# Prompt index scores and prompt attention logits: even and odd heads given separate PSUM tiles, with the softmax buffer and its transposes re-indexed to match

A Trainium2 kernel in Tile, reviewed for correctness before it was run.

## The reference

~~~python
import functools
import jax, jax.numpy as jnp
from jax import lax
import numpy as np
D_MODEL = 1024
BATCH = 1
SEQ = 256
DEPTH = 2
DEC_BATCH = 8
DEC_SEQ = 4
PAST_LEN = 256
PAGE_SIZE = 128
N_BRANCH = 4
POOL_GROUPS = 4
POOL_GROUP_W = 64
POOL_W = POOL_GROUPS * POOL_GROUP_W
POOL_WINDOWS = (2, 4, 8, 16)
POOL_STATE = 15
CONF_W = 256
CONF_K = 31
SCONV_W = 256
SCONV_K = 3
N_HEADS = 8
HEAD_DIM = 64
ATT_W = N_HEADS * HEAD_DIM
IDX_HEADS = 4
IDX_DIM = 64
TOPK_MAX = 256
Q_BLOCK = 128
ROPE_THETA = 10000.0
PE_DIM = 256
D_FF = ((8 * D_MODEL + 3 * 256 - 1) // (3 * 256)) * 256
ALPHA = (2 * DEPTH) ** 0.25
BETA = (8 * DEPTH) ** -0.25
LN_EPS = 1e-5
IN_SPLITS = (N_BRANCH * D_MODEL, POOL_W, 2 * CONF_W, 3 * SCONV_W, ATT_W, ATT_W, ATT_W,
             IDX_HEADS * IDX_DIM, IDX_DIM, IDX_HEADS)
IN_COLS = sum(IN_SPLITS)
kernel_name = 'hybrid_pool_conformer_shortconv_dsa_step'
def layer_norm(x, g, b):
    xf = x.astype(jnp.float32)
    mu = jnp.mean(xf, -1, keepdims=True)
    var = jnp.mean(jnp.square(xf - mu), -1, keepdims=True)
    return ((xf - mu) * lax.rsqrt(var + LN_EPS) * g + b).astype(x.dtype)
def split_cols(z):
    pts = np.cumsum(IN_SPLITS)[:-1].tolist()
    return jnp.split(z, pts, axis=-1)
def rope(x, pos):
    half = x.shape[-1] // 2
    inv = ROPE_THETA ** (-jnp.arange(half, dtype=jnp.float32) / half)
    ang = pos.astype(jnp.float32)[:, None] * inv[None, :]
    cos = jnp.cos(ang)[:, None, :]
    sin = jnp.sin(ang)[:, None, :]
    xf = x.astype(jnp.float32)
    x1, x2 = xf[..., :half], xf[..., half:]
    return jnp.concatenate([x1 * cos - x2 * sin, x2 * cos + x1 * sin], -1).astype(x.dtype)
def causal_dwconv(u, prefix, w):
    ext = jnp.concatenate([prefix.astype(u.dtype), u], axis=1)
    y = lax.conv_general_dilated(ext, w[:, None, :].astype(u.dtype), window_strides=(1,), padding='VALID',
                                 dimension_numbers=('NWC', 'WIO', 'NWC'), feature_group_count=u.shape[-1])
    return y, ext[:, ext.shape[1] - (w.shape[0] - 1):]
def pool_mixer(u, prefix, pos, mix_w, scale):
    n, t, _ = u.shape
    p = prefix.shape[1]
    ext = jnp.concatenate([prefix.astype(u.dtype), u], axis=1)
    extf = ext.astype(jnp.float32)
    cs = jnp.concatenate([jnp.zeros((n, 1, POOL_W), jnp.float32), jnp.cumsum(extf, axis=1)], axis=1)
    end = cs[:, p + 1:p + 1 + t]
    means = []
    for g, win in enumerate(POOL_WINDOWS):
        sl = slice(g * POOL_GROUP_W, (g + 1) * POOL_GROUP_W)
        cnt = jnp.minimum(win, pos + 1).astype(jnp.float32)[None, :, None]
        means.append((end[..., sl] - cs[:, p + 1 - win:p + 1 - win + t, sl]) / cnt)
    pooled = (jnp.concatenate(means, -1) - extf[:, p:]).astype(u.dtype)
    mixed = jnp.einsum('ntgc,gcd->ntgd', pooled.reshape(n, t, POOL_GROUPS, POOL_GROUP_W), mix_w)
    return mixed.reshape(n, t, POOL_W) * scale, ext[:, ext.shape[1] - POOL_STATE:]
def index_scores(qi, ki, wi):
    s = jnp.einsum('nqhd,nkd->nqhk', qi.astype(jnp.float32), ki.astype(jnp.float32)) * IDX_DIM ** -0.5
    return jnp.einsum('nqhk,nqh->nqk', jax.nn.relu(s), wi.astype(jnp.float32)) * IDX_HEADS ** -0.5
def sparse_attend(q, kg, vg, valid):
    logits = jnp.einsum('nqhd,nqkhd->nqhk', q, kg).astype(jnp.float32) * HEAD_DIM ** -0.5
    logits = jnp.where(valid[:, :, None, :], logits, -jnp.inf)
    probs = jax.nn.softmax(logits, axis=-1)
    return jnp.einsum('nqhk,nqkhd->nqhd', probs.astype(vg.dtype), vg)
def dsa_prompt(q, k, v, qi, ki, wi):
    n, s, h, d = q.shape
    nb = s // Q_BLOCK
    ktop = min(TOPK_MAX, s // 4)
    key_pos = jnp.arange(s)
    def to_blocks(a):
        return a.reshape((n, nb, Q_BLOCK) + a.shape[2:]).swapaxes(0, 1)
    def block(args):
        qb, qib, wib, posb = args
        sc = index_scores(qib, ki, wib)
        sc = jnp.where(key_pos[None, None, :] <= posb[None, :, None], sc, -jnp.inf)
        vals, idx = lax.top_k(sc, ktop)
        kg = jax.vmap(lambda a, i: a[i])(k, idx)
        vg = jax.vmap(lambda a, i: a[i])(v, idx)
        return sparse_attend(qb, kg, vg, jnp.isfinite(vals))
    out = lax.map(block, (to_blocks(q), to_blocks(qi), to_blocks(wi), key_pos.reshape(nb, Q_BLOCK)))
    return out.swapaxes(0, 1).reshape(n, s, h, d)
def dsa_sample(q, k, v, qi, ki, wi, layer, cache_k, cache_v, cache_kidx, page_table):
    n, t, h, d = q.shape
    past = page_table.shape[1] * PAGE_SIZE
    n_phys = cache_k.shape[1]
    ktop = min(TOPK_MAX, (past + t) // 4)
    row_ids = layer * n_phys * PAGE_SIZE + (page_table[:, :, None] * PAGE_SIZE
                                            + jnp.arange(PAGE_SIZE)[None, None, :]).reshape(n, past)
    ki_all = jnp.concatenate([cache_kidx.reshape(-1, IDX_DIM)[row_ids].astype(ki.dtype), ki], axis=1)
    sc = index_scores(qi, ki_all, wi)
    qpos = past + jnp.arange(t)
    sc = jnp.where(jnp.arange(past + t)[None, None, :] <= qpos[None, :, None], sc, -jnp.inf)
    vals, idx = lax.top_k(sc, ktop)
    from_past = (idx < past)[..., None, None]
    phys = jax.vmap(lambda r, i: r[i])(row_ids, jnp.clip(idx, 0, past - 1))
    new_i = jnp.clip(idx - past, 0, t - 1)
    kg = jnp.where(from_past, cache_k.reshape(-1, h, d)[phys].astype(k.dtype), jax.vmap(lambda a, i: a[i])(k, new_i))
    vg = jnp.where(from_past, cache_v.reshape(-1, h, d)[phys].astype(v.dtype), jax.vmap(lambda a, i: a[i])(v, new_i))
    return sparse_attend(q, kg, vg, jnp.isfinite(vals))
def trunk_layer(x, pe, pos0, st_pool, st_conf, st_sc, attend,
                w_in, pool_mix, pool_scale, conv_w, conv_b, conv_ln_g, conv_ln_b, sconv_w,
                w_br_pool, w_br_conv, w_br_sconv, w_br_attn, w_o, ln1_g, ln1_b,
                w_ffn_in, w_ffn_out, w_pe, w_pg, ln2_g, ln2_b):
    n, t, _ = x.shape
    pos = pos0 + jnp.arange(t)
    g_cols, u_pool, u_conf, u_sc, q, k, v, qi, ki, wi = split_cols(x @ w_in)
    a_out, new_pool = pool_mixer(u_pool, st_pool, pos, pool_mix, pool_scale)
    ga, gb = jnp.split(u_conf, 2, axis=-1)
    cv, new_conf = causal_dwconv(ga * jax.nn.sigmoid(gb), st_conf, conv_w)
    b_out = jax.nn.silu(layer_norm(cv + conv_b, conv_ln_g, conv_ln_b))
    sb, sc_, sh = jnp.split(u_sc, 3, axis=-1)
    cc, new_sc = causal_dwconv(sc_ * sh, st_sc, sconv_w)
    c_out = sb * cc
    q = rope(q.reshape(n, t, N_HEADS, HEAD_DIM), pos)
    k = rope(k.reshape(n, t, N_HEADS, HEAD_DIM), pos)
    v = v.reshape(n, t, N_HEADS, HEAD_DIM)
    qi = rope(qi.reshape(n, t, IDX_HEADS, IDX_DIM), pos)
    ki = rope(ki[:, :, None, :], pos)[:, :, 0]
    d_out = attend(q, k, v, qi, ki, wi).reshape(n, t, ATT_W)
    gates = jax.nn.sigmoid(g_cols.reshape(n, t, N_BRANCH, D_MODEL))
    merged = (gates[:, :, 0] * (a_out @ w_br_pool) + gates[:, :, 1] * (b_out @ w_br_conv)
              + gates[:, :, 2] * (c_out @ w_br_sconv) + gates[:, :, 3] * (d_out @ w_br_attn))
    x1 = layer_norm(ALPHA * x + merged @ w_o, ln1_g, ln1_b)
    hg, hu = jnp.split(x1 @ w_ffn_in, 2, axis=-1)
    r = ALPHA * x1 + (jax.nn.silu(hg) * hu) @ w_ffn_out
    r = r + (pe @ w_pe) * jax.nn.sigmoid(r @ w_pg)
    y = layer_norm(r, ln2_g, ln2_b)
    return y, (k, v, ki), (new_pool, new_conf, new_sc)
def setup_inputs(seed: int = 0) -> dict:
    key = jax.random.key(seed)
    ks = jax.random.split(key, 40)
    f32 = jnp.float32
    def nrm(i, shape, scale=1.0):
        return jax.random.normal(ks[i], shape, f32) * scale
    n_pages = PAST_LEN // PAGE_SIZE
    n_used = DEC_BATCH * n_pages
    n_phys = n_used + n_used // 4
    page_table = jax.random.permutation(ks[8], n_phys)[:n_used].reshape(DEC_BATCH, n_pages).astype(jnp.int32)
    return {
        'x_prompt': nrm(0, (BATCH, SEQ, D_MODEL)),
        'x_sample': nrm(1, (DEC_BATCH, DEC_SEQ, D_MODEL)),
        'cache_k': nrm(2, (DEPTH, n_phys, PAGE_SIZE, N_HEADS, HEAD_DIM)),
        'cache_v': nrm(3, (DEPTH, n_phys, PAGE_SIZE, N_HEADS, HEAD_DIM)),
        'cache_kidx': nrm(4, (DEPTH, n_phys, PAGE_SIZE, IDX_DIM)),
        'state_pool': nrm(5, (DEPTH, DEC_BATCH, POOL_STATE, POOL_W)),
        'state_conv': nrm(6, (DEPTH, DEC_BATCH, CONF_K - 1, CONF_W)),
        'state_sconv': nrm(7, (DEPTH, DEC_BATCH, SCONV_K - 1, SCONV_W)),
        'page_table': page_table,
        'p_prompt': nrm(9, (DEPTH, BATCH, SEQ, PE_DIM)),
        'p_sample': nrm(10, (DEPTH, DEC_BATCH, DEC_SEQ, PE_DIM)),
        'w_in': nrm(11, (DEPTH, D_MODEL, IN_COLS), D_MODEL ** -0.5),
        'pool_mix': nrm(12, (DEPTH, POOL_GROUPS, POOL_GROUP_W, POOL_GROUP_W), POOL_GROUP_W ** -0.5),
        'pool_scale': 1.0 + nrm(13, (DEPTH, POOL_W), 0.02),
        'conv_w': nrm(14, (DEPTH, CONF_K, CONF_W), CONF_K ** -0.5),
        'conv_b': nrm(15, (DEPTH, CONF_W), 0.02),
        'conv_ln_g': 1.0 + nrm(16, (DEPTH, CONF_W), 0.02),
        'conv_ln_b': nrm(17, (DEPTH, CONF_W), 0.02),
        'sconv_w': nrm(18, (DEPTH, SCONV_K, SCONV_W), SCONV_K ** -0.5),
        'w_br_pool': nrm(19, (DEPTH, POOL_W, D_MODEL), POOL_W ** -0.5 * BETA),
        'w_br_conv': nrm(20, (DEPTH, CONF_W, D_MODEL), CONF_W ** -0.5 * BETA),
        'w_br_sconv': nrm(21, (DEPTH, SCONV_W, D_MODEL), SCONV_W ** -0.5 * BETA),
        'w_br_attn': nrm(22, (DEPTH, ATT_W, D_MODEL), ATT_W ** -0.5 * BETA),
        'w_o': nrm(23, (DEPTH, D_MODEL, D_MODEL), D_MODEL ** -0.5 * BETA),
        'ln1_g': 1.0 + nrm(24, (DEPTH, D_MODEL), 0.02),
        'ln1_b': nrm(25, (DEPTH, D_MODEL), 0.02),
        'w_ffn_in': nrm(26, (DEPTH, D_MODEL, 2 * D_FF), D_MODEL ** -0.5),
        'w_ffn_out': nrm(27, (DEPTH, D_FF, D_MODEL), D_FF ** -0.5 * BETA),
        'w_pe': nrm(28, (DEPTH, PE_DIM, D_MODEL), PE_DIM ** -0.5 * BETA),
        'w_pg': nrm(29, (DEPTH, D_MODEL, D_MODEL), D_MODEL ** -0.5),
        'ln2_g': 1.0 + nrm(30, (DEPTH, D_MODEL), 0.02),
        'ln2_b': nrm(31, (DEPTH, D_MODEL), 0.02),
    }
def reference(x_prompt, x_sample, cache_k, cache_v, cache_kidx, state_pool, state_conv, state_sconv,
              page_table, p_prompt, p_sample,
              w_in, pool_mix, pool_scale, conv_w, conv_b, conv_ln_g, conv_ln_b, sconv_w,
              w_br_pool, w_br_conv, w_br_sconv, w_br_attn, w_o, ln1_g, ln1_b,
              w_ffn_in, w_ffn_out, w_pe, w_pg, ln2_g, ln2_b):
    past = page_table.shape[1] * PAGE_SIZE
    n_b = x_prompt.shape[0]
    dt = x_prompt.dtype
    zero_pool = jnp.zeros((n_b, POOL_STATE, POOL_W), dt)
    zero_conf = jnp.zeros((n_b, CONF_K - 1, CONF_W), dt)
    zero_sc = jnp.zeros((n_b, SCONV_K - 1, SCONV_W), dt)
    y_p, y_s = x_prompt, x_sample
    kp, vp, kip, ks_, vs, kis = [], [], [], [], [], []
    pool_p, pool_s, conf_p, conf_s, sc_p, sc_s = [], [], [], [], [], []
    for i in range(DEPTH):
        lw = (w_in[i], pool_mix[i], pool_scale[i], conv_w[i], conv_b[i], conv_ln_g[i], conv_ln_b[i], sconv_w[i],
              w_br_pool[i], w_br_conv[i], w_br_sconv[i], w_br_attn[i], w_o[i], ln1_g[i], ln1_b[i],
              w_ffn_in[i], w_ffn_out[i], w_pe[i], w_pg[i], ln2_g[i], ln2_b[i])
        y_p, kv_p, st_p = trunk_layer(y_p, p_prompt[i], 0, zero_pool, zero_conf, zero_sc, dsa_prompt, *lw)
        attend_s = functools.partial(dsa_sample, layer=i, cache_k=cache_k, cache_v=cache_v,
                                     cache_kidx=cache_kidx, page_table=page_table)
        y_s, kv_s, st_s = trunk_layer(y_s, p_sample[i], past, state_pool[i], state_conv[i], state_sconv[i],
                                      attend_s, *lw)
        kp.append(kv_p[0]); vp.append(kv_p[1]); kip.append(kv_p[2])
        ks_.append(kv_s[0]); vs.append(kv_s[1]); kis.append(kv_s[2])
        pool_p.append(st_p[0]); conf_p.append(st_p[1]); sc_p.append(st_p[2])
        pool_s.append(st_s[0]); conf_s.append(st_s[1]); sc_s.append(st_s[2])
    return (y_p, y_s,
            jnp.stack(kp), jnp.stack(vp), jnp.stack(kip),
            jnp.stack(ks_), jnp.stack(vs), jnp.stack(kis),
            jnp.stack(pool_p), jnp.stack(pool_s),
            jnp.stack(conf_p), jnp.stack(conf_s),
            jnp.stack(sc_p), jnp.stack(sc_s))
_drawn_inputs = setup_inputs
def setup_inputs(seed=0):
    import zlib
    import numpy as np
    out = dict(_drawn_inputs(seed))
    spreads = {}
    factors = {'cache_k': 8.814,
     'pool_scale': 88.399,
     'conv_b': 8.0,
     'conv_ln_g': 110.785,
     'conv_ln_b': 112.811,
     'cache_v': 3.127,
     'cache_kidx': 3.456,
     'state_sconv': 3.511,
     'w_br_attn': 3.103}
    for name, (base, spread) in spreads.items():
        noise = np.random.default_rng([zlib.crc32(name.encode()), seed]).standard_normal(out[name].shape)
        drawn = base * np.exp(spread * noise) if base else spread * noise
        out[name] = __import__('jax').numpy.asarray(drawn.astype(out[name].dtype))
    for name, factor in factors.items():
        out[name] = (out[name] * factor).astype(out[name].dtype)
    return out
~~~

## The kernel before

This version failed with a data race:

~~~text
PsumBankConflict: PSUM bank conflict (core 0): PE WRITE(ax_885) and the earlier PE WRITE(ax_885) both use PSUM bank 7, partitions 0-31, and nothing orders them: the earlier instruction is PE instruction #363 and engine PE is only synchronized with PE instructions through #288. PSUM collision: two Tensor Engine matmuls from different row tiles (stationary operands at SBUF partitions 0 and 64, tiling mode 64x128) write the same PSUM bank quadrant (partitions 0-127 and 0-127) without ordering. The PE array runs different row tiles of one tiling mode concurrently; on trn2 this is NRT error 1004 (PSUM_COLLISION) at 4 or more fp32 columns per matmul and silently wrong sums at 1-2 columns. Order the two with a semaphore wait, or put them on different banks. (neuron-cc's scheduler fences such pairs, in a pass concourse does not run; Tile serializes the accesses to each PSUM bank.)
Prior Instruction I-886 :  PE Matmult out=[dt.float32@ax_885_set:[[512, 128], [1, 128]]] in=[dt.float32@ki_314_set:[[288, 64], [1, 128]], dt.float32@qi_313_set:[[576, 64], [1, 128]]] start_tensor_calc=True stop_tensor_calc=True tile_size=(64, 128) tile_position=(0, 0) 
Current Instruction I-887 :  PE Matmult out=[dt.float32@ax_885_set+128:[[512, 128], [1, 128]]] in=[dt.float32@ki_314_set+18432:[[288, 64], [1, 128]], dt.float32@qi_313_set+36864:[[576, 64], [1, 128]]] start_tensor_calc=True stop_tensor_calc=True tile_size=(64, 128) tile_position=(64, 0) 
~~~

~~~python
import math
from contextlib import ExitStack
import numpy as np
import concourse.bass as bass
import concourse.tile as tile
from concourse import mybir
from concourse.bass import ds
F32 = mybir.dt.float32
F32R = mybir.dt.float32r
I32 = mybir.dt.int32
AF = mybir.ActivationFunctionType
OP = mybir.AluOpType
AX = mybir.AxisListType
L = 2
D = 1024
KD = 8
TP = 256
NB = 8
TS = 4
NS = NB * TS
N = TP + NS
H = 8
DH = 64
FF = 2816
KF = FF // 128
PHYS = 20
PG = 128
ALPHA = (2 * L) ** 0.25
EPS = 1e-5
TOP_P = 64
TOP_S = 65
NEG = -3.0e38
MARK = -3.3e38
BIG = -1.0e30
G = 8
C_GATE, C_POOL, C_CONF, C_SC, C_Q, C_K, C_V, C_QI, C_KI = 0, 4096, 4352, 4864, 5632, 6144, 6656, 7168, 7424
CE = 30 + TP + NB * 34
PE_ = 15 + TP + NB * 19
SE = 2 + TP + NB * 6
NTILES = L * (27 * 8 + 32 * 8 + 80 + 64 + 44 * 8 + 176 + 16 + 64)
NGROUPS = NTILES // G
def constants():
    c = {}
    half = 32
    inv = np.float32(10000.0) ** (-np.arange(half, dtype=np.float32) / np.float32(half))
    pos = np.concatenate([np.arange(TP), np.tile(TP + np.arange(TS), NB)]).astype(np.float32)
    ang = (pos[:, None] * inv[None, :]).astype(np.float32)
    cos, sin = np.cos(ang).T, np.sin(ang).T
    c["cos"] = np.tile(cos, (4, 1))
    c["sin"] = np.tile(np.concatenate([-sin, sin]), (2, 1))
    c["ident"] = np.eye(128)
    c["o1024"] = np.full((128, 128), 1.0 / 1024)
    c["o256"] = np.full((128, 128), 1.0 / 256)
    q = np.arange(128)
    tri = q[None, :] > q[:, None]
    c["cneg"] = np.concatenate([np.zeros((128, 128)), np.where(tri, NEG, 0.0)], 1)
    c["cbad"] = np.concatenate([np.zeros((128, 128)), tri * 1.0], 1)
    bt = np.arange(NS)
    b_, t_ = bt // TS, bt % TS
    ok = (b_[:, None] == b_[None, :]) & (t_[None, :] <= t_[:, None])
    vb = np.zeros((128, N))
    vb[:NS, TP:] = np.where(ok, 0.0, NEG)
    c["vb"] = vb
    r = np.arange(128)
    rb, rh, rt = r // 16, r // 4 % 4, r % 4
    hs = np.zeros((128, 128))
    hs[:4] = np.arange(4)[:, None] == rh[None, :]
    c["hsel"] = hs
    c["delta"] = ((rb * TS + rt)[:, None] == bt[None, :]) * 1.0
    j, h, t = r // 32, r // 4 % 8, r % 4
    sh = np.zeros((128, 2, 128))
    for f in range(2):
        sh[:NS, f] = bt[:, None] == ((4 * f + j) * TS + t)[None, :]
    c["selh"] = sh.reshape(128, 256)
    c["hmask"] = (h[:, None] == (np.arange(512) // DH)[None, :]) * 1.0
    c["sel16"] = ((j * TS + t)[:, None] == np.arange(16)[None, :]) * 1.0
    win = np.array([2, 4, 8, 16])
    w = win[np.stack([r // 64, 2 + r // 64], 1)]
    c["iwin"] = 1.0 / w
    c["icnt"] = (1.0 / np.minimum(w[:, :, None], np.arange(1, 17)[None, None, :])).reshape(128, 32)
    c["eps"] = np.full((128, 1), EPS)
    off, n = {}, 0
    for k, a in c.items():
        off[k] = (n, a.shape[1])
        n += a.shape[1]
    return np.concatenate(list(c.values()), 1).astype(np.float32), off
CONST, COFF = constants()
NCONST = CONST.shape[1]
PAR = {"pool_scale": (0, 2), "conv_b": (2, 2), "cg": (4, 2), "cb": (6, 2), "g1": (8, 8), "b1": (16, 8),
       "g2": (24, 8), "b2": (32, 8), "conv_w": (40, 62), "sconv_w": (102, 6), "mix": (108, 256)}
NPAR = 364
class Builder:
    def __init__(self, tc, ctx, d):
        self.tc, self.nc, self.d = tc, tc.nc, d
        p = lambda name, **k: ctx.enter_context(tc.tile_pool(name=name, **k))
        self.cst = p("cst", bufs=1)
        self.wp = p("wp", bufs=1)
        self.sb = p("sb", bufs=1)
        self.ps = p("ps", bufs=1, space=bass.MemoryType.PSUM)
        self.keys = []
        self.ngen = 0
        self.groups = {}
        self.AHEAD = 2
    def mm(self):
        return self.ps.tile([128, 512], F32, name="mm", tag="mm", bufs=4)
    def ax(self):
        return self.ps.tile([128, 512], F32, name="ax", tag="ax", bufs=4)
    def s(self, dt=F32, n=N):
        return self.sb.tile([128, n], dt, name="s", tag="s", bufs=12)
    def b(self, shape, dt=F32):
        return self.sb.tile(shape, dt, name="b", tag="b", bufs=14)
    def c(self, k):
        o, n = COFF[k]
        return self.const[:, o:o + n]
    def par(self, k):
        o, n = PAR[k]
        return self.prm[:, o:o + n]
    def load_group(self, g):
        nc = self.nc
        raw = self.wp.tile([128, G * 128], F32, name="wraw", tag="wraw", bufs=3)
        nc.sync.dma_start(raw, self.d["w"][g])
        hi = self.wp.tile([128, G * 128], F32R, name="whi", tag="whi", bufs=3)
        lo = self.wp.tile([128, G * 128], F32R, name="wlo", tag="wlo", bufs=3)
        nc.scalar.activation(hi, raw, AF.Copy)
        nc.vector.tensor_tensor(lo, raw, hi.bitcast(F32), op=OP.subtract)
        self.groups[g] = (hi, lo)
    def W(self, key):
        n = len(self.keys)
        self.keys.append(key)
        g, i = divmod(n, G)
        while self.ngen <= min(g + self.AHEAD, NGROUPS - 1):
            self.load_group(self.ngen)
            self.ngen += 1
        if i == 0:
            self.groups.pop(g - 1, None)
        hi, lo = self.groups[g]
        return hi[:, i * 128:(i + 1) * 128], lo[:, i * 128:(i + 1) * 128]
    def mm3(self, out, key, rh, rl, first, last):
        wh, wl = self.W(key)
        m = self.nc.tensor.matmul
        m(out, wh, rh, start=first, stop=False)
        m(out, wh, rl, start=False, stop=False)
        m(out, wl, rh, start=False, stop=last)
    def proj(self, name, cols, rh, rl, nk, row0=0):
        outs = [self.mm() for _ in cols]
        for k in range(nk):
            for o, c in zip(outs, cols):
                self.mm3(o[:, :N], (name, self.l, row0 + k * 128, c), rh[:, k], rl[:, k], k == 0, k == nk - 1)
        return [o[:, :N] for o in outs]
    def split(self, h, l, src):
        self.nc.scalar.activation(h, src, AF.Copy)
        self.nc.vector.tensor_tensor(l, src, h.bitcast(F32), op=OP.subtract)
    def ln_sum(self, k):
        if k == 0:
            self.st = self.ax()
        self.nc.tensor.matmul(self.st[:, :N], self.c("o1024"), self.xf[:, k], start=k == 0, stop=k == KD - 1)
    def ln(self, g, b, parts):
        nc, xf = self.nc, self.xf
        mu, var = self.st[:, :N], self.ax()[:, :N]
        for k in range(KD):
            nc.vector.tensor_tensor(xf[:, k], xf[:, k], mu, op=OP.subtract)
            sq = self.s()
            nc.scalar.activation(sq, xf[:, k], AF.Square)
            nc.tensor.matmul(var, self.c("o1024"), sq, start=k == 0, stop=k == KD - 1)
        sd = self.s()
        nc.scalar.activation(sd, var, AF.Sqrt, bias=self.c("eps"))
        rs = self.s()
        nc.vector.reciprocal(rs, sd)
        g, b = self.par(g), self.par(b)
        for k in range(KD):
            y = self.s()
            nc.vector.tensor_tensor(y, xf[:, k], rs, op=OP.mult)
            if parts:
                nc.scalar.activation(self.xh[:, k], y, AF.Identity, bias=b[:, k:k + 1], scale=g[:, k:k + 1])
            nc.vector.tensor_scalar(xf[:, k], y, g[:, k:k + 1], b[:, k:k + 1], op0=OP.mult, op1=OP.add)
            if parts:
                nc.vector.tensor_tensor(self.xl[:, k], xf[:, k], self.xh[:, k].bitcast(F32), op=OP.subtract)
    def rope(self, out, ps, rows):
        nc = self.nc
        sw = self.s()
        for a in range(0, rows, 64):
            nc.scalar.activation(sw[a:a + 32], ps[a + 32:a + 64], AF.Copy)
            nc.scalar.activation(sw[a + 32:a + 64], ps[a:a + 32], AF.Copy)
        nc.vector.tensor_tensor(out, ps[:rows], self.c("cos")[:rows], op=OP.mult)
        nc.gpsimd.tensor_tensor(sw[:rows], sw[:rows], self.c("sin")[:rows], op=OP.mult)
        nc.gpsimd.tensor_tensor(out, out, sw[:rows], op=OP.add)
    def qkv(self):
        nc, l = self.nc, self.l
        x = (self.xh, self.xl, KD)
        qi = self.sb.tile([128, 2, N], F32, name="qi", tag="qi", bufs=1)
        ki = self.sb.tile([128, N], F32, name="ki", tag="ki", bufs=1)
        wi = self.sb.tile([4, N], F32, name="wi", tag="wi", bufs=1)
        q, k, v = (self.b([128, 4, N]) for _ in range(3))
        a = self.proj("w_in", [C_QI, C_QI + 128, C_KI, C_Q], *x)
        for i in range(2):
            self.rope(qi[:, i], a[i], 128)
        self.rope(ki[:64], a[2], 64)
        nc.scalar.activation(wi, a[2][64:68], AF.Copy)
        nc.scalar.activation(ki[64:], ki[:64], AF.Copy)
        nc.gpsimd.dma_start(self.d["kio"][l], ki[:64])
        self.rope(q[:, 0], a[3], 128)
        for c in range(1, 4):
            self.rope(q[:, c], self.proj("w_in", [C_Q + 128 * c], *x)[0], 128)
        for c in range(4):
            self.rope(k[:, c], self.proj("w_in", [C_K + 128 * c], *x)[0], 128)
        nc.gpsimd.dma_start(self.d["ko"][l], k)
        for c in range(4):
            nc.scalar.activation(v[:, c], self.proj("w_in", [C_V + 128 * c], *x)[0], AF.Copy)
        nc.gpsimd.dma_start(self.d["vo"][l], v)
        self.q, self.k, self.v, self.qi, self.ki, self.wi = q, k, v, qi, ki, wi
    def local_proj(self):
        nc, l = self.nc, self.l
        x = (self.xh, self.xl, KD)
        se = self.b([128, 2, SE])
        nc.sync.dma_start(se, self.d["sconv_ext"][l])
        ce = self.b([128, 2, CE])
        nc.sync.dma_start(ce, self.d["conv_ext"][l])
        pe = self.b([128, 2, PE_])
        nc.sync.dma_start(pe, self.d["pool_ext"][l])
        def seg(e, c, st, w, n0):
            return (e[:, c, st:st + TP],
                    e[:, c, st + TP:st + TP + NB * w].rearrange("p (b w) -> p b w", b=NB)[:, :, w - TS:w])
        c_out = self.b([128, 2, N])
        sb = self.b([128, 2, N])
        for c in range(2):
            a, = self.proj("w_in", [C_SC + 256 + 128 * c], *x)
            t = self.s()
            nc.scalar.activation(t, a, AF.Copy)
            a, = self.proj("w_in", [C_SC + 512 + 128 * c], *x)
            p, s = seg(se, c, 2, 6, 0)
            nc.vector.tensor_tensor(p, a[:, :TP], t[:, :TP], op=OP.mult)
            nc.vector.tensor_tensor(s, a[:, TP:].rearrange("p (b t) -> p b t", b=NB),
                                    t[:, TP:].rearrange("p (b t) -> p b t", b=NB), op=OP.mult)
        for c in range(2):
            a, = self.proj("w_in", [C_SC + 128 * c], *x)
            nc.scalar.activation(sb[:, c], a, AF.Copy)
        nc.gpsimd.dma_start(self.d["sconvo"][l], se[:, :, TP:])
        sw = self.par("sconv_w")
        n = SE - 2
        for c in range(2):
            cc = self.s(n=n)
            nc.vector.tensor_scalar(cc, se[:, c, 0:n], sw[:, 3 * c:3 * c + 1], None, op0=OP.mult)
            for i in (1, 2):
                nc.vector.scalar_tensor_tensor(cc, se[:, c, i:i + n], sw[:, 3 * c + i:3 * c + i + 1], cc,
                                               op0=OP.mult, op1=OP.add)
            nc.vector.tensor_tensor(c_out[:, c, :TP], cc[:, :TP], sb[:, c, :TP], op=OP.mult)
            nc.vector.tensor_tensor(c_out[:, c, TP:].rearrange("p (b t) -> p b t", b=NB),
                                    cc[:, TP:].rearrange("p (b w) -> p b w", b=NB)[:, :, 2:6],
                                    sb[:, c, TP:].rearrange("p (b t) -> p b t", b=NB), op=OP.mult)
        self.br["sconv"] = self.parts(c_out, 2)
        for c in range(2):
            gb, = self.proj("w_in", [C_CONF + 256 + 128 * c], *x)
            t = self.s()
            nc.scalar.activation(t, gb, AF.Sigmoid)
            ga, = self.proj("w_in", [C_CONF + 128 * c], *x)
            p, s = seg(ce, c, 30, 34, 0)
            nc.vector.tensor_tensor(p, ga[:, :TP], t[:, :TP], op=OP.mult)
            nc.vector.tensor_tensor(s, ga[:, TP:].rearrange("p (b t) -> p b t", b=NB),
                                    t[:, TP:].rearrange("p (b t) -> p b t", b=NB), op=OP.mult)
        nc.gpsimd.dma_start(self.d["convo"][l], ce[:, :, TP:])
        self.ce = ce
        for c in range(2):
            u, = self.proj("w_in", [C_POOL + 128 * c], *x)
            p, s = seg(pe, c, 15, 19, 0)
            nc.scalar.activation(p, u[:, :TP], AF.Copy)
            nc.scalar.activation(s, u[:, TP:].rearrange("p (b t) -> p b t", b=NB), AF.Copy)
        nc.gpsimd.dma_start(self.d["poolo"][l], pe[:, :, TP:])
        s1 = self.b([128, 2, PE_])
        s2 = self.b([128, 2, PE_])
        add = nc.vector.tensor_tensor
        n = PE_
        add(s1[:, :, 1:], pe[:, :, 1:], pe[:, :, :n - 1], op=OP.add)
        add(s2[64:, 0, 3:], s1[64:, 0, 3:], s1[64:, 0, 1:n - 2], op=OP.add)
        add(s2[:, 1, 3:], s1[:, 1, 3:], s1[:, 1, 1:n - 2], op=OP.add)
        add(s1[:, 1, 7:], s2[:, 1, 7:], s2[:, 1, 3:n - 4], op=OP.add)
        add(s2[64:, 1, 15:], s1[64:, 1, 15:], s1[64:, 1, 7:n - 8], op=OP.add)
        pd = self.b([128, 2, N])
        ic = self.c("icnt").rearrange("p (c t) -> p c t", c=2)
        iw = self.c("iwin")
        for c in range(2):
            for r0, src in ((0, s1), (64, s2)):
                rr = slice(r0, r0 + 64)
                sp, ss = seg(src, c, 15, 19, 0)
                ep, es = seg(pe, c, 15, 19, 0)
                t = self.s()
                nc.vector.tensor_tensor(t[rr, :16], sp[rr, :16], ic[rr, c], op=OP.mult)
                nc.vector.tensor_tensor(pd[rr, c, :16], t[rr, :16], ep[rr, :16], op=OP.subtract)
                nc.vector.scalar_tensor_tensor(pd[rr, c, 16:TP], sp[rr, 16:], iw[rr, c:c + 1], ep[rr, 16:],
                                               op0=OP.mult, op1=OP.subtract)
                nc.vector.scalar_tensor_tensor(pd[rr, c, TP:].rearrange("p (b t) -> p b t", b=NB), ss[rr],
                                               iw[rr, c:c + 1], es[rr], op0=OP.mult, op1=OP.subtract)
        mix = self.par("mix")
        o = self.b([128, 2, 2, N], F32R)
        for c in range(2):
            a = self.ax()[:, :N]
            nc.tensor.matmul(a, mix[:, 128 * c:128 * (c + 1)], pd[:, c], start=True, stop=True)
            sc = self.par("pool_scale")[:, c:c + 1]
            nc.scalar.activation(o[:, 0, c], a, AF.Copy, scale=sc)
            nc.vector.scalar_tensor_tensor(o[:, 1, c], a, sc, o[:, 0, c].bitcast(F32), op0=OP.mult, op1=OP.subtract)
        self.br["pool"] = (o[:, 0], o[:, 1])
    def parts(self, src, n):
        o = self.b([128, 2, n, N], F32R)
        for c in range(n):
            self.split(o[:, 0, c], o[:, 1, c], src[:, c])
        return o[:, 0], o[:, 1]
    def conv(self):
        nc = self.nc
        ce, w = self.ce, self.par("conv_w")
        cv = self.b([128, 2, N])
        bias = self.par("conv_b")
        es = [ce[:, c, 30 + TP:].rearrange("p (b w) -> p b w", b=NB) for c in range(2)]
        for j in range(31):
            for c in range(2):
                wj = w[:, 31 * c + j:31 * c + j + 1]
                for o, e in ((cv[:, c, :TP], ce[:, c, j:j + TP]),
                             (cv[:, c, TP:].rearrange("p (b t) -> p b t", b=NB), es[c][:, :, j:j + TS])):
                    if j == 0:
                        nc.vector.tensor_scalar(o, e, wj, bias[:, c:c + 1], op0=OP.mult, op1=OP.add)
                    else:
                        nc.vector.scalar_tensor_tensor(o, e, wj, o, op0=OP.mult, op1=OP.add)
        mu = self.ax()[:, :N]
        for c in range(2):
            nc.tensor.matmul(mu, self.c("o256"), cv[:, c], start=c == 0, stop=c == 1)
        var = self.ax()[:, :N]
        for c in range(2):
            nc.vector.tensor_tensor(cv[:, c], cv[:, c], mu, op=OP.subtract)
            sq = self.s()
            nc.scalar.activation(sq, cv[:, c], AF.Square)
            nc.tensor.matmul(var, self.c("o256"), sq, start=c == 0, stop=c == 1)
        sd = self.s()
        nc.scalar.activation(sd, var, AF.Sqrt, bias=self.c("eps"))
        rs = self.s()
        nc.vector.reciprocal(rs, sd)
        g, b = self.par("cg"), self.par("cb")
        for c in range(2):
            nc.vector.tensor_tensor(cv[:, c], cv[:, c], rs, op=OP.mult)
            nc.vector.tensor_scalar(cv[:, c], cv[:, c], g[:, c:c + 1], b[:, c:c + 1], op0=OP.mult, op1=OP.add)
            t = self.s()
            nc.scalar.activation(t, cv[:, c], AF.Sigmoid)
            nc.vector.tensor_tensor(cv[:, c], cv[:, c], t, op=OP.mult)
        self.br["conv"] = self.parts(cv, 2)
    def topk(self, sc, rows, n, k):
        nc = self.nc
        sc = sc[:rows, :n]
        for r in range(-(-k // 8)):
            left = min(8, k - 8 * r)
            m = self.sb.tile([128, 8], F32, name="m8", tag="m8", bufs=6)
            nc.vector.max(m[:rows], sc)
            if left < 8:
                nc.vector.memset(m[:rows, left:], 3.3e38)
            nc.vector.match_replace(sc, m[:rows], sc, MARK)
    def index_prompt(self):
        nc = self.nc
        wp = self.sb.tile([128, 2, 4], F32, name="wp", tag="wp", bufs=1)
        a = self.ax()
        for i in range(2):
            nc.tensor.transpose(a[:, 4 * i:4 * i + 4], self.wi[:, 128 * i:128 * (i + 1)], self.c("ident")[:4, :4])
        nc.vector.tensor_copy(wp, a[:, :8].rearrange("p (i h) -> p i h", i=2))
        self.bad = []
        for i in range(2):
            n = 128 * (i + 1)
            rl = self.b([128, 4, n])
            hb = 4 // (i + 1)
            for h0 in range(0, 4, hb):
                a = self.ax()[:, :hb * n].rearrange("p (h k) -> p h k", h=hb)
                for h in range(h0, h0 + hb):
                    r = slice(64 * (h % 2), 64 * (h % 2) + 64)
                    nc.tensor.matmul(a[:, h - h0], self.qi[r, h // 2, 128 * i:128 * (i + 1)], self.ki[r, :n],
                                     start=True, stop=True)
                nc.scalar.activation(rl[:, h0:h0 + hb], a, AF.Relu, scale=0.0625)
            sc = self.s()
            nc.vector.scalar_tensor_tensor(sc[:, :n], rl[:, 0], wp[:, i, 0:1], self.c("cneg")[:, 256 - n:],
                                           op0=OP.mult, op1=OP.add)
            for h in range(1, 4):
                nc.vector.scalar_tensor_tensor(sc[:, :n], rl[:, h], wp[:, i, h:h + 1], sc[:, :n],
                                               op0=OP.mult, op1=OP.add)
            self.topk(sc, 128, n, TOP_P)
            nc.vector.scalar_tensor_tensor(sc[:, :n], sc[:, :n], MARK, self.c("cbad")[:, 256 - n:],
                                           op0=OP.not_equal, op1=OP.max)
            self.bad.append(sc)
    def attn_prompt(self):
        nc = self.nc
        ident = self.c("ident")
        vt = self.b([128, 2, 512])
        vs = self.b([NS, 512])
        for i in range(3):
            rows = 128 if i < 2 else NS
            a = self.ax()
            for c in range(4):
                nc.tensor.transpose(a[:rows, 128 * c:128 * (c + 1)], self.v[:, c, 128 * i:128 * i + rows], ident)
            nc.scalar.activation(vt[:, i] if i < 2 else vs, a[:rows], AF.Copy)
        self.vs = vs
        dp = self.b([128, 4, N], F32R), self.b([128, 4, N], F32R)
        self.br["attn"] = dp
        for i in range(2):
            n = 128 * (i + 1)
            hb = 4 // (i + 1)
            st = self.sb.tile([128, 3, 8], F32, name="st", tag="st", bufs=2)
            lgs = []
            for h1 in range(0, 8, 2 * hb):
                lg = self.b([128, 2 * hb, n])
                lgs.append(lg)
                for h0 in range(h1, h1 + 2 * hb, hb):
                    a = self.ax()[:, :hb * n].rearrange("p (h k) -> p h k", h=hb)
                    for h in range(h0, h0 + hb):
                        r = slice(64 * (h % 2), 64 * (h % 2) + 64)
                        nc.tensor.matmul(a[:, h - h0], self.q[r, h // 2, 128 * i:128 * (i + 1)],
                                         self.k[r, h // 2, :n], start=True, stop=True)
                    nc.vector.scalar_tensor_tensor(lg[:, h0 - h1:h0 - h1 + hb],
                                                   self.bad[i][:, None, :n].to_broadcast([128, hb, n]), BIG, a,
                                                   op0=OP.mult, op1=OP.add)
                hs = slice(h1, h1 + 2 * hb)
                nc.vector.tensor_reduce(st[:, 0, hs], lg, axis=AX.X, op=OP.max)
                nc.vector.tensor_scalar(st[:, 0, hs], st[:, 0, hs], -0.125, None, op0=OP.mult)
                for h in range(2 * hb):
                    nc.scalar.activation(lg[:, h], lg[:, h], AF.Exp, scale=0.125, bias=st[:, 0, h1 + h:h1 + h + 1],
                                         accum_out=st[:, 1, h1 + h:h1 + h + 1])
                nc.vector.reciprocal(st[:, 2, hs], st[:, 1, hs])
                for h in range(2 * hb):
                    nc.vector.tensor_scalar(lg[:, h], lg[:, h], st[:, 2, h1 + h:h1 + h + 1], None, op0=OP.mult)
            pts = []
            for kc in range(i + 1):
                pt = self.b([128, 8, 128])
                pts.append(pt)
                for h0 in range(0, 8, 4):
                    a = self.ax().rearrange("p (h q) -> p h q", h=4)
                    for h in range(h0, h0 + 4):
                        lg = lgs[h // (2 * hb)]
                        nc.tensor.transpose(a[:, h - h0], lg[:, h % (2 * hb), 128 * kc:128 * (kc + 1)], ident)
                    nc.scalar.activation(pt[:, h0:h0 + 4], a, AF.Copy)
            o = self.ax().rearrange("p (c q) -> p c q", c=4)
            for c in range(4):
                for kc in range(i + 1):
                    for s in range(2):
                        nc.tensor.matmul(o[64 * s:64 * s + 64, c], vt[:, kc, 128 * c + 64 * s:128 * c + 64 * s + 64],
                                         pts[kc][:, 2 * c + s], start=kc == 0, stop=kc == i)
            self.split(dp[0][:, :, 128 * i:128 * (i + 1)], dp[1][:, :, 128 * i:128 * (i + 1)], o)
    def load_cache(self):
        nc, l, d = self.nc, self.l, self.d
        self.kx = self.sb.tile([128, 4, 2, 128], F32, name="kx", tag="kx", bufs=1)
        self.kt, self.vc = {}, {}
        rows = slice(PHYS * l, PHYS * (l + 1))
        for b in range(NB):
            for g in range(2):
                r = self.page[2 * b + g]
                nc.sync.dma_start(self.kx[64 * (b % 2):64 * (b % 2) + 64, b // 2, g],
                                  d["kidx"][rows][ds(r, 1)].rearrange("a p k -> p (a k)"))
        for hf in range(2):
            for which, dst in (("ck", self.kt), ("cv", self.vc)):
                for b in range(4 * hf, 4 * hf + 4):
                    t = self.sb.tile([128, 2, 4, 128], F32, name="kv", tag="kv", bufs=5)
                    dst[b] = t
                    for g in range(2):
                        r = self.page[2 * b + g]
                        nc.sync.dma_start(t[:, g].rearrange("p c k -> p (c k)"),
                                          d[which][rows][ds(r, 1)].rearrange("a p k -> p (a k)"))
    def index_sample(self):
        nc = self.nc
        qv = self.qi[:, :, TP:].rearrange("p c (g r t) -> p c g r t", g=4, r=2)
        for r in range(2):
            for h in range(4):
                nc.scalar.activation(self.qibd[64 * r:64 * r + 64, :, r, h],
                                     qv[64 * (h % 2):64 * (h % 2) + 64, h // 2, :, r], AF.Copy)
        a = self.ax()
        for p in range(4):
            nc.tensor.matmul(a[32 * p:32 * p + 32, :TP], self.qibd[:, p].rearrange("p r h t -> p (r h t)"),
                             self.kx[:, p].rearrange("p g k -> p (g k)"), start=True, stop=True)
        a2 = self.ax()
        nc.tensor.matmul(a2[:, :NS], self.qibd.rearrange("p g r h t -> p (g r h t)"), self.ki[:, TP:],
                         start=True, stop=True)
        nc.tensor.matmul(a2[:, 64:64 + NS], self.c("hsel")[:4], self.wi[:, TP:], start=True, stop=True)
        rl = self.s()
        nc.scalar.activation(rl[:, :TP], a[:, :TP], AF.Relu, scale=0.0625)
        nc.scalar.activation(rl[:, TP:], a2[:, :NS], AF.Relu, scale=0.0625)
        ws = self.sb.tile([128, NS], F32, name="ws", tag="ws", bufs=1)
        nc.vector.tensor_tensor(ws, a2[:, 64:64 + NS], self.c("delta"), op=OP.mult)
        a = self.ax()
        nc.tensor.matmul(a[:NS, :N], ws, rl, start=True, stop=True)
        sc = self.s()
        nc.vector.tensor_tensor(sc[:NS], a[:NS, :N], self.c("vb")[:NS], op=OP.add)
        self.topk(sc, NS, N, TOP_S)
        nc.vector.tensor_scalar(sc[:NS], sc[:NS], MARK, BIG, op0=OP.not_equal, op1=OP.mult)
        self.sbias = sc
    def attn_sample(self):
        nc = self.nc
        ident = self.c("ident")
        dp = self.br["attn"]
        for c in range(4):
            for s in range(2):
                nc.scalar.activation(self.qbd[64 * s:64 * s + 64, c, :, 2 * c + s],
                                     self.q[64 * s:64 * s + 64, c, TP:].rearrange("p (b t) -> p b t", b=NB), AF.Copy)
        for f in range(2):
            a = self.ax()
            nc.tensor.matmul(a[:, :N], self.c("selh")[:NS, 128 * f:128 * (f + 1)], self.sbias[:NS],
                             start=True, stop=False)
            for c in range(4):
                nc.tensor.matmul(a[:, TP:N], self.qbd[:, c, 4 * f:4 * f + 4].rearrange("p b h t -> p (b h t)"),
                                 self.k[:, c, TP:], start=False, stop=False)
            for c in range(4):
                for j in range(4):
                    nc.tensor.matmul(a[32 * j:32 * j + 32, :TP],
                                     self.qbd[:, c, 4 * f + j].rearrange("p h t -> p (h t)"),
                                     self.kt[4 * f + j][:, :, c], start=False, stop=c == 3)
            st = self.sb.tile([128, 3], F32, name="sts", tag="sts", bufs=2)
            nc.vector.tensor_reduce(st[:, 0:1], a[:, :N], axis=AX.X, op=OP.max)
            nc.vector.tensor_scalar(st[:, 0:1], st[:, 0:1], -0.125, None, op0=OP.mult)
            p = self.s()
            nc.scalar.activation(p, a[:, :N], AF.Exp, scale=0.125, bias=st[:, 0:1], accum_out=st[:, 1:2])
            nc.vector.reciprocal(st[:, 2:3], st[:, 1:2])
            a = self.ax()
            for kc in range(2):
                nc.tensor.transpose(a[:, 128 * kc:128 * (kc + 1)], p[:, 128 * kc:128 * (kc + 1)], ident)
            nc.tensor.transpose(a[:NS, 256:384], p[:, TP:], ident)
            pt = self.sb.tile([128, 3, 128], F32, name="pst", tag="pst", bufs=2)
            nc.scalar.activation(pt[:, :2], a[:, :256].rearrange("p (k r) -> p k r", k=2), AF.Copy)
            nc.scalar.activation(pt[:NS, 2], a[:NS, 256:384], AF.Copy)
            a = self.ax()
            nc.tensor.matmul(a, pt[:NS, 2], self.vs, start=True, stop=False)
            for kc in range(2):
                for j in range(4):
                    nc.tensor.matmul(a[32 * j:32 * j + 32], pt[:, kc, 32 * j:32 * j + 32],
                                     self.vc[4 * f + j][:, kc].rearrange("p c k -> p (c k)"),
                                     start=False, stop=kc == 1)
            m = self.b([128, 512])
            nc.vector.scalar_tensor_tensor(m, a, st[:, 2:3], self.c("hmask"), op0=OP.mult, op1=OP.mult)
            a = self.ax()
            for c in range(4):
                nc.tensor.matmul(a[:, 16 * c:16 * c + 16], m[:, 128 * c:128 * (c + 1)], self.c("sel16"),
                                 start=True, stop=True)
            w = slice(TP + 16 * f, TP + 16 * f + 16)
            self.split(dp[0][:, :, w], dp[1][:, :, w], a[:, :64].rearrange("p (c t) -> p c t", c=4))
    def gate(self, i):
        for j in range(KD):
            a, = self.proj("w_in", [C_GATE + 1024 * i + 128 * j], self.xh, self.xl, KD)
            g = self.sb.tile([128, N], F32, name="g", tag="g", bufs=16)
            self.nc.scalar.activation(g, a, AF.Sigmoid)
            self.gates[i, j] = g
    def branch(self, i, name, nk):
        nc = self.nc
        w, short = ("w_br_" + name), i == 0
        h, l = self.br.pop(name)
        for j in range(KD):
            a, = self.proj(w, [128 * j], h, l, nk)
            g = self.gates.pop((i, j))
            if self.first:
                nc.vector.tensor_tensor(self.m[:, j], a, g, op=OP.mult)
            else:
                t = self.s()
                nc.vector.tensor_tensor(t, a, g, op=OP.mult)
                if self.last:
                    nc.vector.tensor_tensor(t, t, self.m[:, j], op=OP.add)
                    self.split(self.mh[:, j], self.ml[:, j], t)
                else:
                    nc.gpsimd.tensor_tensor(self.m[:, j], self.m[:, j], t, op=OP.add)
    def big(self, dt):
        a, b = self.b([128, 4, N], dt), self.b([128, 4, N], dt)
        return Pair(a, b)
    def layer(self, l):
        nc, d = self.nc, self.d
        self.l = l
        self.prm = self.sb.tile([128, NPAR], F32, name="prm", tag="prm", bufs=1)
        nc.sync.dma_start(self.prm, d["par"][l])
        self.br, self.gates = {}, {}
        self.load_cache()
        self.qkv()
        self.index_prompt()
        self.index_sample()
        self.local_proj()
        self.gate(0)
        self.gate(2)
        self.m = self.big(F32)
        self.attn_prompt()
        self.attn_sample()
        self.conv()
        self.first, self.last = True, False
        self.branch(0, "pool", 2)
        self.first = False
        self.gate(1)
        self.branch(2, "sconv", 2)
        self.gate(3)
        self.branch(1, "conv", 2)
        self.mh, self.ml = self.big(F32R), self.big(F32R)
        self.last = True
        self.branch(3, "attn", 4)
        for j in range(KD):
            a, = self.proj("w_o", [128 * j], self.mh, self.ml, KD)
            nc.vector.scalar_tensor_tensor(self.xf[:, j], self.xf[:, j], ALPHA, a, op0=OP.mult, op1=OP.add)
            if j:
                self.ln_sum(j - 1)
        pin = self.b([128, 2, N])
        nc.sync.dma_start(pin, d["p"][l])
        pr = self.b([128, 2, 2, N], F32R)
        self.split(pr[:, 0], pr[:, 1], pin)
        pp = self.big(F32)
        for j in range(KD):
            a, = self.proj("w_pe", [128 * j], pr[:, 0], pr[:, 1], 2)
            nc.scalar.activation(pp[:, j], a, AF.Copy)
            if j == 0:
                self.ln_sum(KD - 1)
        self.ln("g1", "b1", True)
        hid = {}
        for i in range(KF):
            if i == 0:
                hg, hu = self.proj("w_ffn_in", [0, FF], self.xh, self.xl, KD)
            else:
                hg, = self.proj("w_ffn_in", [128 * i], self.xh, self.xl, KD)
                hu, = self.proj("w_ffn_in", [FF + 128 * i], self.xh, self.xl, KD)
            t = self.s()
            nc.scalar.activation(t, hg, AF.Sigmoid)
            nc.vector.tensor_tensor(t, t, hg, op=OP.mult)
            nc.vector.tensor_tensor(t, t, hu, op=OP.mult)
            if i % 2 == 0:
                ht = self.b([128, 2, 2, N], F32R)
            self.split(ht[:, 0, i % 2], ht[:, 1, i % 2], t)
            hid[i] = (ht[:, 0, i % 2], ht[:, 1, i % 2])
        for j in range(KD):
            a = self.mm()[:, :N]
            for k in range(KF):
                self.mm3(a, ("w_ffn_out", l, 128 * k, 128 * j), hid[k][0], hid[k][1], k == 0, k == KF - 1)
            nc.vector.scalar_tensor_tensor(self.xf[:, j], self.xf[:, j], ALPHA, a, op0=OP.mult, op1=OP.add)
            self.split(self.xh[:, j], self.xl[:, j], self.xf[:, j])
        for j0 in range(0, KD, 4):
            aa = self.proj("w_pg", [128 * (j0 + j) for j in range(4)], self.xh, self.xl, KD)
            for j in range(j0, j0 + 4):
                t = self.s()
                nc.scalar.activation(t, aa[j - j0], AF.Sigmoid)
                nc.vector.tensor_tensor(t, t, pp[:, j], op=OP.mult)
                nc.vector.tensor_tensor(self.xf[:, j], self.xf[:, j], t, op=OP.add)
                self.ln_sum(j)
        self.ln("g2", "b2", l + 1 < L)
    def run(self):
        nc, d = self.nc, self.d
        self.xf = self.cst.tile([128, KD, N], F32, name="xf")
        self.xh = self.cst.tile([128, KD, N], F32R, name="xh")
        self.xl = self.cst.tile([128, KD, N], F32R, name="xl")
        for k in range(0, KD, 2):
            nc.sync.dma_start(self.xf[:, k:k + 2], d["x"][:, k:k + 2])
            self.split(self.xh[:, k:k + 2], self.xl[:, k:k + 2], self.xf[:, k:k + 2])
        for g in range(2):
            self.load_group(g)
        self.ngen = 2
        self.const = self.cst.tile([128, NCONST], F32, name="const")
        nc.sync.dma_start(self.const, d["const"])
        self.pt = self.cst.tile([1, 2 * NB], I32, name="pt")
        nc.sync.dma_start(self.pt, d["page"])
        self.page = [nc.sync.value_load(self.pt[0:1, i:i + 1], min_val=0, max_val=PHYS - 1) for i in range(2 * NB)]
        self.qbd = self.cst.tile([128, 4, NB, H, TS], F32, name="qbd")
        nc.gpsimd.memset(self.qbd, 0.0)
        self.qibd = self.cst.tile([128, 4, 2, 4, TS], F32, name="qibd")
        nc.gpsimd.memset(self.qibd, 0.0)
        for l in range(L):
            self.layer(l)
        for k in range(KD):
            nc.sync.dma_start(d["y"][:, k], self.xf[:, k])
        assert len(self.keys) == NTILES, (len(self.keys), NTILES)
class Pair:
    def __init__(self, a, b):
        self.t = a, b
    def __getitem__(self, i):
        k = i[1]
        return self.t[k // 4][:, k % 4]
INS = {
    "x": (128, KD, N), "w": (NGROUPS, 128, G * 128), "const": (128, NCONST), "par": (L, 128, NPAR),
    "ck": (L * PHYS, 128, 512), "cv": (L * PHYS, 128, 512), "kidx": (L * PHYS, 64, 128), "p": (L, 128, 2, N),
    "conv_ext": (L, 128, 2, CE), "pool_ext": (L, 128, 2, PE_), "sconv_ext": (L, 128, 2, SE), "page": (1, 2 * NB),
}
OUTS = {
    "y": (128, KD, N), "ko": (L, 128, 4, N), "vo": (L, 128, 4, N), "kio": (L, 64, N),
    "poolo": (L, 128, 2, PE_ - TP), "convo": (L, 128, 2, CE - TP), "sconvo": (L, 128, 2, SE - TP),
}
def build():
    import concourse.bacc as bacc
    nc = bacc.Bacc("TRN2", target_bir_lowering=False, num_devices=1)
    d = {}
    for name, shape in INS.items():
        dt = I32 if name == "page" else F32
        d[name] = nc.dram_tensor(f"in_{name}_dram", shape, dt, kind="ExternalInput").ap()
    for name, shape in OUTS.items():
        d[name] = nc.dram_tensor(f"out_{name}_dram", shape, F32, kind="ExternalOutput").ap()
    with tile.TileContext(nc) as tc, ExitStack() as ctx:
        b = Builder(tc, ctx, d)
        b.run()
    return nc, b.keys
def feature_major(a):
    t, f = a.shape
    return np.ascontiguousarray(a.T.reshape(f // 128, 128, t).transpose(1, 0, 2))
def tokens(p, s):
    return np.concatenate([p.reshape(-1, p.shape[-1]), s.reshape(-1, s.shape[-1])])
def lay_out(inp, keys):
    f = np.float32
    inp = {k: np.asarray(v) for k, v in inp.items()}
    a = {}
    a["x"] = feature_major(tokens(inp["x_prompt"], inp["x_sample"]))
    w = np.zeros((NGROUPS, 128, G, 128), f)
    for n, (name, l, r, c) in enumerate(keys):
        blk = inp[name][l, r:r + 128, c:c + 128]
        w[n // G, :, n % G, :blk.shape[1]] = blk
    a["w"] = w.reshape(NGROUPS, 128, G * 128)
    a["const"] = CONST
    par = np.zeros((L, 128, NPAR), f)
    def put(k, v):
        o, n = PAR[k]
        par[:, :, o:o + n] = v
    col = lambda v: v.reshape(L, -1, 128).transpose(0, 2, 1)
    for k, v in (("pool_scale", "pool_scale"), ("conv_b", "conv_b"), ("cg", "conv_ln_g"), ("cb", "conv_ln_b"),
                 ("g1", "ln1_g"), ("b1", "ln1_b"), ("g2", "ln2_g"), ("b2", "ln2_b")):
        put(k, col(inp[v]))
    taps = lambda v: v.reshape(L, v.shape[1], 2, 128).transpose(0, 3, 2, 1).reshape(L, 128, -1)
    put("conv_w", taps(inp["conv_w"]))
    put("sconv_w", taps(inp["sconv_w"]))
    mix = np.zeros((L, 2, 64, 2, 2, 64), f)
    for g in range(4):
        mix[:, g % 2, :, g // 2, g % 2] = inp["pool_mix"][:, g]
    put("mix", mix.reshape(L, 128, 256))
    a["par"] = par
    a["ck"] = np.ascontiguousarray(
        inp["cache_k"].reshape(L * PHYS, PG, 4, 128).transpose(0, 3, 2, 1)).reshape(L * PHYS, 128, 512)
    a["cv"] = np.ascontiguousarray(inp["cache_v"]).reshape(L * PHYS, PG, 512)
    a["kidx"] = np.ascontiguousarray(inp["cache_kidx"].reshape(L * PHYS, PG, 64).transpose(0, 2, 1))
    a["p"] = np.stack([feature_major(tokens(inp["p_prompt"][l], inp["p_sample"][l])) for l in range(L)])
    def ext(state, n):
        e = np.zeros((L, 128, 2, n + TP + NB * (n + TS)), f)
        v = e[..., n + TP:].reshape(L, 128, 2, NB, n + TS)
        v[..., :n] = state.reshape(L, NB, n, 2, 128).transpose(0, 4, 3, 1, 2)
        return e
    a["conv_ext"] = ext(inp["state_conv"], 30)
    a["pool_ext"] = ext(inp["state_pool"], 15)
    a["sconv_ext"] = ext(inp["state_sconv"], 2)
    a["page"] = inp["page_table"].astype(np.int32, copy=False).reshape(1, 2 * NB)
    for k, shape in INS.items():
        assert a[k].shape == shape, (k, a[k].shape, shape)
    return {f"in_{k}_dram": v for k, v in a.items()}
def collect(o):
    tm = lambda a: np.ascontiguousarray(a.transpose(*range(a.ndim - 3), -1, -2, -3)).reshape(*a.shape[:-3], a.shape[-1], -1)
    y = tm(o["y"])
    k, v = tm(o["ko"]), tm(o["vo"])
    ki = np.ascontiguousarray(o["kio"].transpose(0, 2, 1))
    heads = lambda a, s, t: np.ascontiguousarray(a).reshape(L, s, t, H, DH)
    out = [y[:TP].reshape(1, TP, D), y[TP:].reshape(NB, TS, D)]
    out += [heads(k[:, :TP], 1, TP), heads(v[:, :TP], 1, TP), ki[:, :TP].reshape(L, 1, TP, DH)]
    out += [heads(k[:, TP:], NB, TS), heads(v[:, TP:], NB, TS), ki[:, TP:].reshape(L, NB, TS, DH)]
    for name, n in (("poolo", 15), ("convo", 30), ("sconvo", 2)):
        e = tm(o[name])
        out.append(np.ascontiguousarray(e[:, :n]).reshape(L, 1, n, 256))
        out.append(np.ascontiguousarray(e[:, n:].reshape(L, NB, n + TS, 256)[:, :, TS:]))
    return tuple(out)
def kernel(**inputs):
    from concourse.bass_utils import run_bass_kernel_spmd as _run
    nc, keys = build()
    r = _run(nc, [lay_out(inputs, keys)], core_ids=[0])
    return collect({k: r.results[0][f"out_{k}_dram"] for k in OUTS})
~~~

## The change

Prompt scores contract over 64 rows, so even heads use SBUF partitions 0-63 and odd heads partitions 64-127, which are two row tiles of the PE array. The change gives each parity its own `ax` tile, so matmuls from different row tiles never share a PSUM bank while both tiles are live. Index scores return to natural head order through a strided evacuation. Attention logits stay in parity order inside `lg`, and the later transposes look up the right slot.

~~~diff
--- before.py
+++ after.py
@@ -359,16 +359,15 @@
         self.bad = []
         for i in range(2):
             n = 128 * (i + 1)
             rl = self.b([128, 4, n])
-            hb = 4 // (i + 1)
-            for h0 in range(0, 4, hb):
-                a = self.ax()[:, :hb * n].rearrange("p (h k) -> p h k", h=hb)
-                for h in range(h0, h0 + hb):
-                    r = slice(64 * (h % 2), 64 * (h % 2) + 64)
-                    nc.tensor.matmul(a[:, h - h0], self.qi[r, h // 2, 128 * i:128 * (i + 1)], self.ki[r, :n],
-                                     start=True, stop=True)
-                nc.scalar.activation(rl[:, h0:h0 + hb], a, AF.Relu, scale=0.0625)
+            a = [self.ax()[:, :2 * n].rearrange("p (h k) -> p h k", h=2) for _ in range(2)]
+            for h in range(4):
+                r = slice(64 * (h % 2), 64 * (h % 2) + 64)
+                nc.tensor.matmul(a[h % 2][:, h // 2], self.qi[r, h // 2, 128 * i:128 * (i + 1)], self.ki[r, :n],
+                                 start=True, stop=True)
+            for e in range(2):
+                nc.scalar.activation(rl[:, e::2], a[e], AF.Relu, scale=0.0625)
             sc = self.s()
             nc.vector.scalar_tensor_tensor(sc[:, :n], rl[:, 0], wp[:, i, 0:1], self.c("cneg")[:, 256 - n:],
                                            op0=OP.mult, op1=OP.add)
             for h in range(1, 4):
@@ -399,16 +398,16 @@
             lgs = []
             for h1 in range(0, 8, 2 * hb):
                 lg = self.b([128, 2 * hb, n])
                 lgs.append(lg)
-                for h0 in range(h1, h1 + 2 * hb, hb):
-                    a = self.ax()[:, :hb * n].rearrange("p (h k) -> p h k", h=hb)
-                    for h in range(h0, h0 + hb):
-                        r = slice(64 * (h % 2), 64 * (h % 2) + 64)
-                        nc.tensor.matmul(a[:, h - h0], self.q[r, h // 2, 128 * i:128 * (i + 1)],
-                                         self.k[r, h // 2, :n], start=True, stop=True)
-                    nc.vector.scalar_tensor_tensor(lg[:, h0 - h1:h0 - h1 + hb],
-                                                   self.bad[i][:, None, :n].to_broadcast([128, hb, n]), BIG, a,
+                a = [self.ax()[:, :hb * n].rearrange("p (h k) -> p h k", h=hb) for _ in range(2)]
+                for h in range(h1, h1 + 2 * hb):
+                    r = slice(64 * (h % 2), 64 * (h % 2) + 64)
+                    nc.tensor.matmul(a[h % 2][:, (h - h1) // 2], self.q[r, h // 2, 128 * i:128 * (i + 1)],
+                                     self.k[r, h // 2, :n], start=True, stop=True)
+                for e in range(2):
+                    nc.vector.scalar_tensor_tensor(lg[:, hb * e:hb * (e + 1)],
+                                                   self.bad[i][:, None, :n].to_broadcast([128, hb, n]), BIG, a[e],
                                                    op0=OP.mult, op1=OP.add)
                 hs = slice(h1, h1 + 2 * hb)
                 nc.vector.tensor_reduce(st[:, 0, hs], lg, axis=AX.X, op=OP.max)
                 nc.vector.tensor_scalar(st[:, 0, hs], st[:, 0, hs], -0.125, None, op0=OP.mult)
@@ -425,9 +424,10 @@
                 for h0 in range(0, 8, 4):
                     a = self.ax().rearrange("p (h q) -> p h q", h=4)
                     for h in range(h0, h0 + 4):
                         lg = lgs[h // (2 * hb)]
-                        nc.tensor.transpose(a[:, h - h0], lg[:, h % (2 * hb), 128 * kc:128 * (kc + 1)], ident)
+                        nc.tensor.transpose(a[:, h - h0], lg[:, hb * (h % 2) + h % (2 * hb) // 2,
+                                                             128 * kc:128 * (kc + 1)], ident)
                     nc.scalar.activation(pt[:, h0:h0 + 4], a, AF.Copy)
             o = self.ax().rearrange("p (c q) -> p c q", c=4)
             for c in range(4):
                 for kc in range(i + 1):
~~~

## The check

The check is the build for the chip, then a run in the instruction-level simulator with its race detector on. The run must end, and the outputs must be finite and agree with the reference within bounds. The ways it can end:

A. it passes
B. a data race: two accesses to the same memory (SBUF, PSUM or DRAM) that nothing orders, a PSUM bank conflict among them
C. a semaphore race: a wait that different increments can meet, or an increment or clear that is not ordered with a wait and can change what the wait sees
D. deadlock or hang: instructions wait on each other for ever, whether the build finds the cycle, the simulator stops, or the run times out
E. NaN or inf turns up in an output or on the way
F. wrong values: finite, but they differ from the reference by more than the check allows
G. a read of memory that was never written or still holds another tile's data, or an access out of bounds
H. the build refuses the kernel: no space, an operand or instruction that the hardware rules do not allow, or a check of the builder such as low-precision accumulation
I. the chip stops the program with an error

## The review, before the run

**Row tiles and banks (the reported fault).** Matmuls over 64 rows appear only in `index_prompt` and in the logits of `attn_prompt`. Both now write `a[h % 2]`, and `r` also depends only on `h % 2`. Partitions 0-63 therefore feed `a[0]` and partitions 64-127 feed `a[1]`. Each `ax` tile is `[128, 512]` F32, a full 2 KiB bank, so the two parities cannot share one while both tiles are live.

**Other partial-row matmuls.** `self.c("hsel")[:4]`, `selh[:NS]`, `pt[:NS, 2]` and the `wi` transposes all start at partition 0, so none forms a second row tile. The `o[64 * s:...]`, `a[32 * p:...]` and `a[32 * j:...]` outputs use all 128 rows and differ only by column tile. They land in disjoint quadrants, which the Trainium skill's PSUM page allows in one bank.

**Bank reuse.** `ax` has 4 slots and the new code needs 2 at once. In `attn_prompt` with i=1, the two trips of `h1` use four tiles. A slot is rewritten only after its ACT or DVE reader finishes, and that reader waited for the last matmul into it. Reuse by the other row tile is therefore ordered through the reader.

**Slot order and deadlock.** First writes go `a[0]` (h even), then `a[1]` (h odd), the order of allocation. Neither tile needs a third `ax` tile before it can be read. The first-write order of `b` tiles (`rl`, `lg`, `pt`) is unchanged. At i=1 the live `b` tiles are q, k, ce, the sconv and pool parts, vt, vs, two dp, two lg and two pt. That is 13 of 14, or 14 until v is released, as before.

**Sizes.** Index scores take 2·128 or 2·256 columns. Logits take `hb * n` = 4·128 or 2·256 = 512. All fit one bank.

**Head order, index scores.** `a[e][:, h // 2]` holds heads e and e+2. `rl[:, e::2]` writes slots e and e+2, so `rl[:, h]` is head h and `wp[:, i, h]` still matches. Both slices have two entries.

**Head order, logits.**
- i=0 (hb=4): `a[e]` holds heads e, e+2, e+4, e+6, which go to `lg[:, 4e:4e+4]`. The transpose index is `4*(h%2) + h%8//2`; head 5 gives 4+2=6, which is the third odd head. Correct.
- i=1 (hb=2): `h1` is 0 or 4, so parity is preserved. Head 6 is in `lgs[1]` at slot `0 + 6%4//2` = 1. It was written at `a[0][:, (6-4)//2]`, also slot 1. Correct.
- Python evaluates `h % (2 * hb) // 2` left to right, as intended.

The maximum, the exp bias, `accum_out` and the reciprocal all use the same `lg` slot, so softmax is consistent under the permutation. `self.bad[i]` is shared by all heads. After the transpose `pt[:, h]` is in natural order, which `pts[kc][:, 2 * c + s]` expects.

**PSUM accumulation.** Changed matmuls use `start=True, stop=True`. A later `start` in the same bank clears bits, not data. The two halves of `o` occupy different quadrants, and each column block finishes before the next starts.

**Uninitialised reads.** Both halves of `lg` and all four slots of `rl` are written before use. Evacuations read exactly the written columns.

**ACT and DVE on one bank.** `split` on `o` is ordered by the `hi` result.

**Numerics.** The products and softmax arithmetic are the same. Masked logits near -1e30 give exp 0, and every row keeps at least one valid key. In `index_sample` and `attn_sample` the block-diagonal queries, `selh`, `delta`, `hmask` and `sel16` agree with their (batch, head, token) row order.

**Least trusted place.** `rl[:, e::2]` is the only newly introduced stepped slice and needs correct count handling. Behind it are stages after the earlier stop, whose results that failed run did not show: sample attention and top-k near-ties.

A 0.81, B 0.06, C 0.01, D 0.03, E 0.01, F 0.04, G 0.01, H 0.02, I 0.01.

Forecast: A

## The result

The version passed the check.

## Why

**Row tiles and PSUM banks.** The earlier run decides what had to change. Its message names two matmuls with stationary operands at SBUF partitions 0 and 64, both writing `ax_885`. Their outputs are 128 columns wide at offsets 0 and 128. The old loops write that pattern in `index_prompt` at i=0, heads 0 and 1, because the operands are `ki` and `qi`, n is 128 in that function only at i=0, and each head takes one block of n columns.

In the new code both the operand rows and the destination follow the parity of h. The rows are `r = slice(64 * (h % 2), 64 * (h % 2) + 64)`, and the outputs are `a[h % 2][:, h // 2]` and `a[h % 2][:, (h - h1) // 2]`. Each `ax` tile is `[128, 512]` F32, one full 2 KiB bank, so partitions 0-63 and 64-127 write different banks while the two tiles are live. In both loops, matmuls that share a tile now come from one row tile. Choosing the tile by `h // 2` would have put heads 0 and 1 back in one bank, as in the message.

**Slot reuse.** `ax` has `bufs=4`, so a bank used by one row tile can later be used by the other. Each tile is read before its slot is taken again: by the Relu activation in `index_prompt`, and by `scalar_tensor_tensor` in `attn_prompt`. That reader waits for the matmuls, and the next writer waits for the reader. The new code holds two tiles at a time and needs no third before it can read, so four slots are enough.

**Bank width.** The index tiles hold `2 * n` columns, 256 or 512. The logit tiles hold `hb * n`: 4·128 at i=0 and 2·256 at i=1, both 512. Keeping all four index heads in one tile at n=256 would have needed 1024 columns.

**Head order in the index scores.** `a[e]` holds heads e and e+2, and `rl[:, e::2]` writes those two slots. `rl[:, h]` is therefore still paired with `wp[:, i, h]`. A contiguous write `rl[:, 2 * e:2 * e + 2]` would have put head 2 in slot 1. The scores would then be finite but weighted wrongly, and top-k could pick other keys.

**Head order in attention.** `lg` holds even heads in its first `hb` slots and odd heads in the rest. Maximum, exp bias, `accum_out` and reciprocal all index by slot, so softmax needs no head number. Natural order returns only in the transpose index, `hb * (h % 2) + h % (2 * hb) // 2`. Head 5 at i=0 gives 4 + 2 = 6; head 6 at i=1 gives slot 1 of `lgs[1]`. Leaving the old index `h % (2 * hb)` would have fetched head 2 for head 1 at i=0, and its probabilities would have multiplied another head's values. The passing comparison speaks against any such permutation.

**What the evidence does not settle.** The earlier run's message shows one conflict, so whether the old logits loop in `attn_prompt` would have been reported too is not known; its rows and shared tile had the same form. Neither half of the change was run alone. How close the outputs came to the bounds, or top-k to a tie, is not shown.

## On a chip

The Trainium skill's PSUM page says different row tiles must not access one bank at the same time and leaves the ordering to software; the two changed loops meet this with separate banks, and with the reader's wait when a bank is reused, but no chip run is shown. Small differences in ScalarE's table-evaluated Exp, Sqrt and Sigmoid could move values or flip a near-tie in a later top-k; the Trainium skill's ScalarE page reports fits that are not fp32-exact, and nothing shown measures this kernel's margin.

## The review in hindsight

The forecast was right. The step that decided it was tying operand rows and destination to the same expression: "Partitions 0-63 therefore feed `a[0]` and partitions 64-127 feed `a[1]`." It then carried the argument past the first use of a bank, noting that reuse by the other row tile is "ordered through the reader".

The second deciding step was working heads 5 and 6 through the write index and the transpose index for both values of `hb`. That closed the likeliest new fault, a silent head permutation. It also checked that the remaining partial-row matmuls start at partition 0, so no other pair of row tiles was left behind the first reported one. No real flaw shows.

## What to carry to other kernels

When matmuls contract over fewer than 128 rows, list the starting SBUF partition of each operand beside the PSUM bank it writes; the failing run shows that two row tiles of one tiling mode writing the same bank quadrant with nothing ordering them is a conflict even when their columns are disjoint. When the repair regroups outputs by row tile, it can also permute them, so follow a few concrete indices from the matmul through every later reader. Check as well that the regrouped tile still fits one bank and that slot reuse is ordered by a reader.
